# A change to a kernel

A Trainium2 kernel in raw Bass. Each change is traced through the code before it is run; then its result is given, and at the end why.

## The inputs

From the reference program:

~~~python
D_MODEL = 1024
BATCH = 1
SEQ = 256
DEPTH = 1
GRID_W = 64
CTX_LEN = 256
MLSTM_HEADS = 4
MLSTM_DH = 128
MLSTM_W = MLSTM_HEADS * MLSTM_DH
MLSTM_CHUNK = 64
QK_CONV = 3
N_GATES = 4 * MLSTM_HEADS
ATTN_HEADS = 8
KV_HEADS = 2
ATTN_DH = 64
ATTN_W = ATTN_HEADS * ATTN_DH
KV_W = KV_HEADS * ATTN_DH
GQA_GROUP = ATTN_HEADS // KV_HEADS
WINDOW = 128
ATTN_BLOCK = 128
ROPE_BASE = 10000.0
ROPE_AXIS_PAIRS = ATTN_DH // 4
MIX_W = MLSTM_W + ATTN_W
IN_SPLITS = (2 * MLSTM_W, 3 * MLSTM_W, 4 * MLSTM_W, 4 * MLSTM_W + N_GATES,
             4 * MLSTM_W + N_GATES + ATTN_W, 4 * MLSTM_W + N_GATES + ATTN_W + KV_W)
IN_COLS = 4 * MLSTM_W + N_GATES + ATTN_W + 2 * KV_W
D_FF = 2816
FFN_CONV = 3
EPS = 1e-6
DEPTH_2 = 2
N_EVEN = (DEPTH_2 + 1) // 2
N_ODD = DEPTH_2 // 2
CHUNK = 128
Q_BLOCK = 128
RET_HEADS = 8
RET_DK = 64
RET_DV = 64
RET_WIDTH = RET_HEADS * RET_DV
SSD_HEADS = 8
SSD_HEADDIM = 64
SSD_INNER = SSD_HEADS * SSD_HEADDIM
SSD_GROUPS = 2
SSD_STATE = 128
SSD_CONV = 5
def setup_inputs(seed=0):
    out = dict(first_inputs(seed))
    for name, value in second_inputs(seed + 1).items():
        if name != "x":
            out[name + "_2"] = value
    return out
def setup_inputs(seed=0):
    import zlib
    import numpy as np
    out = dict(_drawn_inputs(seed))
    spreads = {}
    factors = {'norm_mix': 8.0,
     'norm_ffn': 6.684,
     'qk_conv_b': 43.503,
     'mlstm_norm': 8.0,
     'attn_sink': 8.0,
     'ffn_conv_b': 8.0,
     'ssd_conv_b_2': 6.353,
     'ssd_d_2': 8.0,
     'ssd_norm_w_2': 7.917,
     'ret_gn_w_2': 8.0,
     'mla_q_norm_w_2': 8.0,
     'mla_kv_norm_w_2': 8.0,
     'final_norm_w_2': 7.741}
    for name, (base, spread) in spreads.items():
        noise = np.random.default_rng([zlib.crc32(name.encode()), seed]).standard_normal(out[name].shape)
        drawn = base * np.exp(spread * noise) if base else spread * noise
        out[name] = jnp.asarray(drawn.astype(out[name].dtype))
    for name, factor in factors.items():
        out[name] = (out[name] * factor).astype(out[name].dtype)
    return out
~~~

## The kernel

This version passes the check below. Parts that the changes do not touch are left out, as marked.

~~~python
from contextlib import ExitStack
import numpy as np
import concourse.bass as bass
from concourse import mybir
from concourse.alu_op_type import AluOpType as ALU
ACT = mybir.ActivationFunctionType
F32 = mybir.dt.float32
F32R = mybir.dt.float32r
AX_X = mybir.AxisListType.X
P = 128
D = 1024
KD = D // P
CTX = LAT = 256
TOK = CTX + LAT
TT = TOK // P
L0, L1 = CTX, TOK
EPS = 1e-6
# ... lines 18 to 33 left out
def constant_tables():
# ... lines 35 to 38 left out
    after = np.where(s <= t, 0.0, NEG)
# ... lines 40 to 48 left out
    tables = (
# ... lines 50 to 52 left out
        {"upto": upto, "since": since, "half_mean": (p[:, None] // 64 == p[None, :] // 64) / 64.0,
# ... lines 54 to 57 left out
        {"ident": np.eye(P), "ones": np.ones((P, P)),
# ... lines 59 to 125 left out
        self.engine, self.sem, self.n = engine, sem, 0
# ... lines 127 to 130 left out
def build(nc, dram, small_at, tables_at, layers=3):
# ... lines 132 to 135 left out
    with ExitStack() as stack:
# ... lines 137 to 147 left out
        fixed = sb("fixed", [P, 3 * P])
# ... lines 149 to 170 left out
        with nc.sbuf_tensor("scratch", [P, 2 * KD * TOK], F32) as scratch:
# ... lines 172 to 178 left out
        bank = [stack.enter_context(nc.psum_tensor(f"bank{i}", [P, 512], F32)) for i in range(3)]
        cond_b = stack.enter_context(nc.psum_tensor("cond_b", [P, 1024], F32))
# ... lines 181 to 198 left out
        (C0, room0), (C1, room1), (C2, room2) = (tables(i) for i in range(3))
        ident, ones, halves = (fixed[:, i * P:(i + 1) * P] for i in range(3))
# ... lines 201 to 247 left out
        v_mean, gn_inv, sq_2 = c(2, 4), c(32), c(512)
# ... lines 249 to 253 left out
        sq_r = [sq_sum[:, :], work[:, 2, :], sq_2, scratch[:, 0:512]]
# ... lines 255 to 267 left out
        att2.update(peak=c(32), nmax=c(32), total=c(32), q_scale=c(2), q_minus=c(2))
        names = [
# ... lines 270 to 281 left out
            "swap_done", "log_ready", "rt_sum", "sd_sum", "rt_s", "rt_e", "rt_p", "rt_o", "rt_y",
            "gn_mid", "gn_inv", "gn_in", "gn_sum", "gn_spread", "gn_std", "gn_act", "gn_done", "dt_cols", "dt_ready", "dt_log", "gn_gate", "sd_t", "sd_tt", "sd_b", "sd_s",
            "sd_arg", "sd_e", "sd_p", "sd_o", "sd_y", "sn_in", "sn_sq", "sn_acc", "sn_sum", "sn_std", "sn_inv", "sn_spread",
# ... lines 285 to 322 left out
        def columns(t0, t1):
            return slice(t0 - 24, t1 - 24) if t0 == L0 else slice(t0, t1)
        late = columns(L0, L1)
# ... lines 326 to 347 left out
        def _(sp):
# ... lines 349 to 354 left out
                sp.dma_start(raw_slot(f, u), source(f, u)).then_inc(full[g % SLOTS], 16)
                if g >= SLOTS and f0.every < SLOTS:
                    load_carried(f0, u0)
                if f.every >= SLOTS:
                    load_carried(f, u)
            def load_ada(k):
                if k - 16 >= SLOTS:
                    sp.wait_ge(s["ada_sum"], sums_after[k - SLOTS + 1])
                sp.dma_start(ada_w[:, k % SLOTS, :], dram[f"ada{k // 48}"][k % 48]).then_inc(ada_full[k % SLOTS], 16)
            def load_carried(f, u):
                if u % f.every == 0 and u < f.carry:
                    for q in range(f.number):
                        load_ada(f.first_ada + u // f.every * f.number + q)
            def load_first_ada(a, b):
                for q in range(a, b):
                    sp.dma_start(first_ada[:, q, :], dram["ada0"][q]).then_inc(first_ada_in[q], 16)
            sp.dma_start(cond_t, dram["cond_t"].rearrange("p (k m) -> p k m", k=KD)).then_inc(s["cond_t_in"], 16)
            load_first_ada(0, 3)
            sp.dma_start(X[:, :, L0:L1], dram["x"]).then_inc(s["x_in"], 16)
            sp.dma_start(X[:, :, 0:L0], dram["ctx"]).then_inc(s["x_in"], 16)
            sp.dma_start(fixed[:, :], dram["table3"]).then_inc(s["fixed_in"], 16)
            load_first_ada(3, 8)
            g = 0
            for name in run:
                f = ph[name]
                if name == "qm":
                    sp.wait_ge(s["cond_ready"], 1)
                    sp.dma_start(cond[:, :, :], dram["cond1"]).then_inc(s["cond_in"], 16)
                for u in range(f.units):
                    load(g)
                    if g == 1:
                        load_first_ada(8, 16)
                    if g == 2:
                        sp.dma_start(room0, dram["table0"]).then_inc(s["tables_in"], 16)
                        sp.dma_start(cond[:, 0, :], dram["cond0"][:, 0, :]).then_inc(s["cond_in"], 16)
                    g += 1
            if layers < 3:
                sp.wait_ge(s["x_ready"], 1)
                if layers == 2:
                    sp.wait_ge(s["taken"], ph["ckv"].first_taken)
                sp.dma_start(dram["out"], X[:, :, L0:L1]).then_inc(s["out_done"], 16)
                sp.wait_ge(s["out_done"], 16)
            else:
                for half in range(2):
                    a, b = half * KD // 2, (half + 1) * KD // 2
                    sp.wait_ge(s["x_ready"], 2 + half)
                    sp.dma_start(dram["out"][:, a:b, :], X[:, a:b, L0:L1]).then_inc(s["out_done"], 16)
                sp.wait_ge(s["out_done"], 32)
        @block.tensor
        def _(pe):
            norms = [0]
            halved = [0]
            h_ready = [0]
            def room(t):
                if t in shared:
# ... lines 410 to 415 stand in the diff
                return pe.matmul(out, w_l, x_h, start=False, stop=last)
            def token_sums(t0, t1, joint=False, halves=False):
                norms[0] += 1
                lat = range(L0 // P, TT)
                cols = [(i, sq_sum, i * P) for i in range(t0 // P, t1 // P)]
                tail = [(i, work[:, 1, i * P:(i + 1) * P]) for i in (lat if joint else range(t0 // P, t1 // P))]
                if norms[0] == 1:
                    tail = []
                if joint:
                    cols += [(i + 2, std, i * P) for i in lat]
                    tail += [(i + 2, work[:, 1, (i - 2) * P:(i - 1) * P]) for i in lat]
                pe.wait_ge(s["sums_in"], norms[0])
                for n, (i, sums, a) in enumerate(cols):
                    last = pe.matmul(bank[5][:, i:i + 1], sums[:, a:a + P], ones[:, 0:1], start=(n == 0),
                                     stop=(not tail and n == len(cols) - 1))
                if halves:
                    halved[0] += 1
                    pe.wait_ge(s["sq_half"], halved[0])
                elif tail:
                    pe.wait_ge(s["squared"], norms[0] * KD)
                for n, (i, squares) in enumerate(tail):
                    if halves and i == L0 // P:
                        pe.wait_ge(s["squared"], norms[0] * KD)
                    if joint and n == 2:
                        pe.wait_ge(s["next_squared"], KD)
                    last = pe.matmul(bank[5][:, i:i + 1], squares, ones[:, 0:1], start=False, stop=(n == len(tail) - 1))
                last.then_inc(s["sum_ready"], 1)
            def spread_inverse(t0, t1, lat=2):
                pe.wait_ge(s["inverse_ready"], norms[0])
                for i in range(t0 // P, t1 // P):
                    late = i >= L0 // P
                    column = inverse[:, i + lat - 2:i + lat - 1] if late else inverse[:, i:i + 1]
                    last = pe.matmul(bank[5][:, i * P:(i + 1) * P], column.to_broadcast([P, P]), ident,
                                     start=True, stop=True)
                last.then_inc(s["inverse_spread"], 1)
            def feature_sums(t0, t1):
                token_sums(t0, t1, halves=t0 < L0 and norms[0] > 0)
                spread_inverse(t0, t1)
            def ada_chunk(q):
                pe.wait_ge(first_ada_in[q], 16)
                k = q % KD
                for g in range(4):
                    last = pe.matmul(bank[3 + q // KD][32 * g:32 * g + 32, 0:LAT], cond_t[:, k, :],
                                     first_ada[:, q, g * LAT:(g + 1) * LAT], start=(k == 0), stop=(k == KD - 1))
                if k == KD - 1:
                    last.then_inc(s["ada_half"], 1)
            def ada_columns(half):
                pe.wait_ge(s["ada_rows"], half + 1)
                picked = ident.rearrange("p (g c) -> p g c", g=4)[:, :, 0:2]
                out = bank[6][:, 16 * half:16 * half + 16].rearrange("p (g j m) -> p j g m", g=4, j=2)
                for j in range(2):
                    last = pe.matmul(out[:, j], ada_rows[:, half, j * P:(j + 1) * P], picked, start=True, stop=True)
                last.then_inc(s["ada_cols"], 1)
            def first_linear(gate):
                f = ph["va_gates"]
# ... lines 471 to 490 left out
            def spread_last(u):
                if u == 4:
                    for i in range(2, TT):
                        last = pe.matmul(bank[5][:, i * P:(i + 1) * P], inverse[:, i:i + 1].to_broadcast([P, P]),
                                         ident, start=True, stop=True)
# ... lines 496 to 500 left out
            def linear(name, t0, t1, K=KD, hi=None, lo=None, M=P, gate=None, after=None, first=0, early=False):
# ... lines 502 to 504 left out
                cols = columns(t0, t1) if name[:-1] in ("up", "down", "out") else slice(t0, t1)
# ... lines 506 to 599 left out
            def gate_rows():
                pe.wait_ge(s["cum_taken"], 1)
                for d in range(2):
                    for i in range(TT):
                        pe.matmul(bank[3 + d][0:MH, i * P:(i + 1) * P], g_bias[:, d, i, :], ident,
                                  start=True, stop=True)
                for d in range(2):
                    for i in range(2):
                        last = pe.matmul(bank[5][0:MH, d * LAT + i * P:d * LAT + (i + 1) * P],
                                         g_cum[:, d, 2 + i, :], ident, start=True, stop=True)
# ... lines 610 to 627 left out
                    f, u, k0, k1, t0 = ph["km"], (c - 4) // 2, c % 2 * 4, c % 2 * 4 + 4, 0
                else:
                    f, u, k0, k1, t0 = ph["qm" if c < 20 else "om"], c % 4, 0, KD, L0
                t = f.first_taken + u
                if k0 == 0:
                    pe.wait_ge(s["split"], 2 * (f.first_unit + u + 1))
                    room(t)
                w_h, w_l = (part_slot(x, f, u, KD) for x in (w_hi, w_lo))
                for k in range(k0, k1):
                    last = three(bank_of(t)[:, 0:TOK - t0], w_h[:, k], w_l[:, k], h_hi[:, k, t0:], h_lo[:, k, t0:],
                                 k == 0, k == KD - 1)
                if k1 == KD:
                    last.then_inc(s["steps"], 1)
            def mixer0():
                m = att0
                def scores(j):
                    p, t = divmod(j, 2)
                    if j:
                        pe.wait_ge(s["att_m"], 2 * j)
                    for e in range(2):
                        r = slice(64 * e, 64 * e + 64)
                        last = pe.matmul(bank[2 + e][:, :], qa[r, p, t * P:(t + 1) * P], ka[r, p // 2, :],
                                         start=True, stop=True)
                    last.then_inc(s["att_s"], 2)
                def turn(a):
                    pe.wait_ge(s["att_e"], a + 1)
                    if a:
                        pe.wait_ge(s["att_pt"], a)
                    for i in range(TT):
                        last = pe.transpose(bank[4][:, i * P:(i + 1) * P], m["prob"][a % 3][:, i * P:(i + 1) * P],
                                            ident)
                    last.then_inc(s["att_t"], 1)
                def values(p):
                    pe.wait_ge(s["att_pt"], 4 * p + 4)
                    if p:
                        pe.wait_ge(s["att_y"], p)
                    else:
                        pe.wait_ge(s["ml_rows"], 1)
                    for i in range(TT):
                        for e in range(2):
                            pe.matmul(bank[5][64 * e:64 * e + 64, 0:LAT], va[:, i, p // 2 * 64:p // 2 * 64 + 64],
                                      m["turned"][(2 * p + e) % 4][:, i, :], start=(i == 0), stop=(i == TT - 1))
                    pe.wait_ge(s["att_inv"], p + 1)
                    for t in range(2):
                        for e in range(2):
                            a = 4 * p + 2 * t + e
                            last = pe.matmul(bank[5][64 * e:64 * e + 64, LAT + t * P:LAT + (t + 1) * P],
                                             m["total"][:, a:a + 1].to_broadcast([P, 64]), ident,
                                             start=True, stop=True)
                    last.then_inc(s["att_o"], 1)
                chunk(0)
                chunk(1)
                pe.wait_ge(s["rope_ready"], 1)
                pe.wait_ge(s["rows_taken"], 1)
                scores(0)
# ... lines 683 to 688 stand in the diff
                    if j >= 2 and j % 2 == 0:
                        values(j // 2 - 1)
                    chunk(c + 1)
# ... lines 692 to 697 stand in the diff
                pe.wait_ge(s["ml_rows"], 1)
                pe.wait_ge(s["conv_act"], 2 * MH)
                for t in range(2):
                    for d in range(2):
                        c = (2 * t + d) * MH
                        last = pe.matmul(bank[1][:, c:c + MH], rows[0:MH, 2 + d, t * P:(t + 1) * P],
                                         ident[0:MH, 0:MH], start=True, stop=True)
                last.then_inc(s["ml_cols"], 1)
                def spread(h):
                    if h == 1:
                        pe.wait_ge(s["ml_em"], 1)
                    if h >= 2:
                        pe.wait_ge(s["ml_e"], h - 1)
                    pe.matmul(bank[h % 2][:, :], ident[0:MH, h:h + 1].to_broadcast([MH, P]), rows[0:MH, 0:2, :],
                              start=True, stop=True).then_inc(s["ml_bcast"], 1)
                def scores(h):
                    if h == 1:
                        pe.wait_ge(s["att_y"], AH // 2)
                    if h >= 2:
                        pe.wait_ge(s["ml_p"], h - 1)
                    for i in range(TT):
                        last = pe.matmul(ml_scores(h)[i // 2][:, (i % 2) * LAT:(i % 2 + 1) * LAT],
                                         km[:, h, i * P:(i + 1) * P], qm[:, h, :], start=True, stop=True)
                    last.then_inc(s["ml_s"], 1)
                def sums(h):
                    pe.wait_ge(s["ml_p"], h + 1)
                    if h in (1, 3):
                        pe.wait_ge(s["ml_h"], h // 2 + 1)
                    for d in range(2):
                        for t in range(2):
                            for i in range(TT):
                                a = 512 * d + t * (MD + 1)
                                last = pe.matmul(ml_sums(h)[:, a:a + MD + 1],
                                                 prob_m[h % 3][:, d * TT + i, t * P:(t + 1) * P], vm[:, i, h, :],
                                                 start=(i == 0), stop=(i == TT - 1))
                    last.then_inc(s["ml_num"], 1)
                spread(0)
                spread(1)
                scores(0)
                scores(1)
                spread(2)
                sums(0)
                spread(3)
                scores(2)
                scores(3)
                sums(1)
# ... lines 744 to 749 stand in the diff
                        last = pe.transpose(bank[4 + h // 2][:, h % 2 * LAT + t * P:h % 2 * LAT + (t + 1) * P],
                                            hm[:, t, h, :], ident)
                    if h % 2:
                        last.then_inc(s["ml_t"], 1)
            def out_first():
                f = ph["out0"]
                order = (4, 5, 6, 7, 0, 1, 2, 3)
                def one(u, k):
                    w_h, w_l = (part_slot(x, f, u, KD)[:, k] for x in (w_hi, w_lo))
                    return three(bank_of(f.first_taken + u)[:, 0:LAT], w_h, w_l, h_hi[:, k, late],
                                 h_lo[:, k, late], k == order[0], k == order[-1])
                def with_attention():
                    pe.wait_ge(s["ya_low"], 1)
                    for u in range(BANKS):
                        pe.wait_ge(s["split"], 2 * (f.first_unit + u + 1))
                        for k in order[:4]:
                            one(u, k)
                def with_mlstm():
                    for u in range(BANKS):
                        for k in order[4:]:
                            if u == 0:
                                pe.wait_ge(s["ml_y"], k + 1)
                            last = one(u, k)
                        last.then_inc(s["steps"], 1)
                return with_attention, with_mlstm
            def attention(m, a0, heads, q, k, v):
                count = 2 * heads
                def scores(a):
                    h, t = head_of(a)
                    if a == 2:
                        pe.wait_ge(s["taken"], ph["out2"].first_taken)
                    if a >= 4:
                        pe.wait_ge(s["att_e"], a0 + a - 3)
                    pe.matmul(score_bank(a)[:, :], q(h)[:, t * P:(t + 1) * P], k(h),
                              start=True, stop=True).then_inc(s["att_s"], 1)
                def turn(a):
                    pe.wait_ge(s["att_p"], a + 1)
                    if a >= 2:
                        pe.wait_ge(s["att_pt"], a0 + a - 1)
                    for i in range(TT):
                        last = pe.transpose(bank[2 + a % 2][:, i * P:(i + 1) * P],
                                            m["prob"][a % 4][:, i * P:(i + 1) * P], ident)
                    last.then_inc(s["att_t"], 1)
                def values(p):
                    pe.wait_ge(s["att_pt"], a0 + 4 * p + 4)
                    if p >= 2:
                        pe.wait_ge(s["att_y"], a0 // 4 + p - 1)
                    for i in range(TT):
                        for e in range(2):
                            h = 2 * p + e
                            last = pe.matmul(bank[4 + p % 2][64 * e:64 * e + 64, 0:LAT], v(h, i),
                                             m["turned"][h % 4][:, i, :], start=(i == 0), stop=(i == TT - 1))
# ... lines 802 to 807 stand in the diff
                        for n in (a + 3, a + 4):
                            if n < count:
                                scores(n)
                    if a % 4 == 1 and a > 4:
                        values(a // 4 - 1)
                values(heads // 2 - 1)
            def mixer1():
                def ret_scores(p):
                    for n, j in enumerate((2, 0, 1)):
                        if p:
                            pe.wait_ge(s["rt_p"], 3 * p - 2 + n)
                        for i in ((j,) if j < 2 else (2, 3)):
                            for e in range(2):
                                r = slice(64 * e, 64 * e + 64)
                                out = bank[3 * e + j][:, (i - 2) * LAT:(i - 1) * LAT] if j == 2 else bank[3 * e + j][:, :]
                                last = pe.matmul(out, t1[r, 4 + p, i * P:(i + 1) * P],
                                                 t1[r, p, L0:L1] if j == 2 else t1[r, p, :], start=True, stop=True)
                        last.then_inc(s["rt_s"], 1)
                def weighted(p, v, taken, out, done, probs):
                    if p >= 2:
                        pe.wait_ge(taken, p - 1)
                    b = bank[out + p % 2]
                    for i in range(TT):
                        for e in range(2):
                            h = 2 * p + e
                            q = probs[h % len(probs)]
                            lat = i >= 2
                            last = pe.matmul(b[64 * e:64 * e + 64, L0 if lat else 0:L1], v[:, i, h * 64:(h + 1) * 64],
                                             q[:, 2, (i - 2) * LAT:(i - 1) * LAT] if lat else q[:, i, :],
                                             start=(i == 0), stop=(i == TT - 1))
                    last.then_inc(done, 1)
                def ret_weighted(p):
                    pe.wait_ge(s["rt_p"], 3 * p + 3)
                    weighted(p, vr, s["rt_y"], 6, s["rt_o"], ra)
                def ssd_weighted(p):
                    pe.wait_ge(s["sd_p"], 6 * p + 6)
                    weighted(p, xt, s["sd_y"], 5, s["sd_o"], ea)
                def spread(q):
                    h, d = divmod(q, 2)
                    if q >= 3:
                        pe.wait_ge(s["sd_e"], q - 2)
                    pe.matmul(decay_bank(q)[:, :], picks[0:40, h:h + 1].to_broadcast([40, P]), grow[0:40, d, :],
                              start=True, stop=True).then_inc(s["sd_b"], 1)
                def ssd_scores(g):
                    for i in range(3):
                        if g:
                            pe.wait_ge(s["sd_p"], 10 + i)
                        if i < 2:
                            last = pe.matmul(bank[i][:, :], t1[:, 20 + g, i * P:(i + 1) * P], t1[:, 22 + g, :],
                                             start=True, stop=True)
                        else:
                            for n in (2, 3):
                                last = pe.matmul(bank[2][:, (n - 2) * LAT:(n - 1) * LAT],
                                                 t1[:, 20 + g, n * P:(n + 1) * P], t1[:, 22 + g, L0:L1],
                                                 start=True, stop=True)
                        last.then_inc(s["sd_s"], 1)
                def group_spread(i):
                    if i >= 2:
                        pe.wait_ge(s["gn_done"], i - 1)
                    for t in range(TT):
                        n = 2 * (TT * i + t)
                        for e in range(2):
                            last = pe.matmul(bank[5 + i % 2][64 * e:64 * e + 64, t * P:(t + 1) * P],
# ... lines 871 to 879 stand in the diff
                    for i in range(TT):
                        n = (TT * d + i) * RH
                        pe.matmul(bank[6 + d][0:32, i * P:(i + 1) * P], sums_flat[:, n:n + 32], ident,
                                  start=True, stop=True)
                        last = pe.matmul(bank[6 + d][32:40, i * P:(i + 1) * P], sums_flat[:, n:n + RH], ident,
                                         start=True, stop=True)
                last.then_inc(s["rows_ready"], 1)
                pe.wait_ge(s["rows_taken"], 2)
                for p in range(RH // 2):
# ... lines 889 to 894 stand in the diff
                    ret_weighted(p)
                ssd_scores(0)
                pe.wait_ge(s["rt_y"], 4)
                spread(2)
# ... lines 899 to 911 stand in the diff
                spread(6)
                group_spread(2)
                spread(7)
                group_spread(3)
                spread(8)
                spread(9)
                spread(10)
                pe.wait_ge(s["gn_done"], 4)
                ssd_weighted(0)
                spread(11)
# ... lines 922 to 930 stand in the diff
                        ssd_weighted(3)
                    if k == 2:
                        pe.wait_ge(s["sn_acc"], 4)
                        for i in range(TT):
                            last = pe.matmul(bank[5][:, i:i + 1], sn_sum[:, i * P:(i + 1) * P], ones[:, 0:1],
                                             start=True, stop=True)
                        last.then_inc(s["sn_sum"], 1)
                    if k == 3:
                        pe.wait_ge(s["sn_inv"], 1)
                        for i in range(TT):
                            last = pe.matmul(bank[5][:, i * P:(i + 1) * P], token_inv[:, i:i + 1].to_broadcast([P, P]),
                                             ident, start=True, stop=True)
                        last.then_inc(s["sn_spread"], 1)
                return rest
            def ssd_prepare(u):
                if u == 0:
                    pe.wait_ge(s["conv_act"], 8 + 8)
                    for i in range(TT):
                        if i >= 2:
                            pe.wait_ge(s["sd_tt"], i - 1)
                        for j in range(4):
                            last = pe.transpose(bank[5 + i % 2][:, j * P:(j + 1) * P],
                                                t1[:, 16 + j, i * P:(i + 1) * P], ident)
                        last.then_inc(s["sd_t"], 1)
                    pe.wait_ge(s["taken"], ph["vr"].first_taken)
                    for i in range(TT):
                        last = pe.matmul(bank[7][:, 16 * i:16 * i + 16], dt_rows[0:16, i * P:(i + 1) * P],
                                         ident[0:16, 0:16], start=True, stop=True)
                    last.then_inc(s["dt_cols"], 1)
                else:
                    pe.wait_ge(s["lf_ready"], 2)
                    cumulate(la, dtmp, (0, 8), RH, bank[7], C1).then_inc(s["cum_ready"], 1)
            def latent_keys(u):
                if u == 0:
                    pe.wait_ge(s["lk_in"], 1)
                    for i in range(TT):
                        last = pe.matmul(bank[6][:, i:i + 1], std[:, i * P:(i + 1) * P], ones[:, 0:1],
                                         start=True, stop=True)
                    last.then_inc(s["lk_sum"], 1)
                if u == 2:
                    pe.wait_ge(s["lk_inv"], 1)
                    for i in range(TT):
                        last = pe.matmul(bank[5][:, i * P:(i + 1) * P], token_inv[:, i:i + 1].to_broadcast([P, P]),
                                         ident, start=True, stop=True)
                    last.then_inc(s["lk_spread"], 1)
            def latent_queries():
                pe.wait_ge(s["lq_in"], 1)
                for i in range(2):
                    last = pe.matmul(bank[7][:, i:i + 1], sq_sum[:, i * P:(i + 1) * P], ones[:, 0:1],
                                     start=True, stop=True)
                last.then_inc(s["lq_sum"], 1)
            def ffn(n, t0, t1):
                feature_sums(t0, t1)
                linear(f"up{n}", t0, t1, gate=next_h(), early=True)
                linear(f"down{n}", t0, t1, K=KF, hi=hidden_hi, lo=hidden_lo,
# ... lines 986 to 1050 left out
        def _(act):
# ... lines 1052 to 1079 left out
            def load_sqrt():
                act.wait_ge(s["fixed_in"], 16)
                act.activation(token_m[:, 0, 7:8], ones[:, 0:1], ACT.Sqrt)
# ... lines 1083 to 1092 left out
            def rms_std(t0, t1, joint=False):
# ... lines 1094 to 1096 left out
                last = act.activation(out[:, a:b], bank[5][:, a:b], ACT.Sqrt, scale=1.0 / D, bias=EPS)
                if joint:
                    last = act.activation(out[:, TT:TT + 2], bank[5][:, TT:TT + 2], ACT.Sqrt, scale=1.0 / D,
                                          bias=EPS * EPS)
# ... lines 1101 to 1107 left out
            def shift_h(n, which, both):
                for k in range(KD):
                    act.wait_ge(s["h_work"], h_count[0] + k + 1)
                    for a, b, m in ([(0, L0, 1)] if both else []) + [(L0, L1, 0)]:
                        last = act.activation(h_hi[:, k, slice(a, b) if both else late], scaled_at(n, k)[:, a:b], ACT.Identity,
                                              bias=mod[:, n % 2, 24 * which + k, m:m + 1])
                    last.then_inc(s["h_round"], 1)
                h_count[0] += KD
            def round_hidden(n, i, t0, t1):
                act.wait_ge(s["hid_in"], KF * n + i + 1)
                act.activation(hidden_hi[:, i, columns(t0, t1)], work[:, i % 3, t0:t1], ACT.Copy).then_inc(s["hid_round"], 1)
            def softplus_part(ready, x):
                act.wait_ge(s["lf_in"], ready)
                chain.then(act.activation(x, x, ACT.Exp))
                act.activation(x, x, ACT.Ln, bias=1.0).then_inc(s["lf_exp"], 1)
            def attention(m, a0, heads, scale, sinks):
                def exps(a):
# ... lines 1125 to 1129 left out
                    e = act.activation(m["prob"][a % 4], src, ACT.Exp, bias=m["nmax"][:, a:a + 1],
                                       scale=scale if sinks else m["q_scale"][:, t:t + 1],
                                       accum_out=m["total"][:, a:a + 1])
                    if sinks:
                        e = act.activation(m["esink"][:, a:a + 1], S("sink")[:, h:h + 1],
                                           ACT.Exp, bias=m["nmax"][:, a:a + 1])
# ... lines 1136 to 1177 left out
            def down_and_both_squares():
                f = ph["down0"]
                act.wait_ge(s["wide_in"], 1)
                chain.then(act.activation(wide[:, :], wide[:, :], ACT.Sqrt))
# ... lines 1182 to 1233 left out
            def mixer0():
                m = att0
                rounds = {3: 2, 5: 1, 7: 1, 9: 1, 11: 1, 15: 2, 16: 1, 17: 1, 18: 1, 19: 1, 20: 1, 21: 1, 22: 1, 23: 1}
                def exps(a):
# ... lines 1238 to 1240 left out
                    act.activation(m["prob"][a % 3], m["masked"][a % 2], ACT.Exp, bias=m["nmax"][:, a:a + 1],
                                   scale=AD ** -0.5, accum_out=m["total"][:, a:a + 1])
                    h = head_of(a)[0]
                    act.activation(m["esink"][:, a:a + 1], S("sink")[:, h:h + 1], ACT.Exp,
                                   bias=m["nmax"][:, a:a + 1]).then_inc(s["att_e"], 1)
# ... lines 1246 to 1283 left out
            for h in range(MH):
# ... lines 1285 to 1290 left out
                for d in range(2):
                    for i in range(2):
                        act.activation(e[:, d * TT + i, :], bank[h % 2][:, d * LAT:(d + 1) * LAT], ACT.Exp, scale=-1.0,
                                       bias=g_bias[:, d, i, h:h + 1])
                for d in range(2):
                    for i in range(2):
                        last = act.activation(e[:, d * TT + 2 + i, :], narg[h % 2][:, d, i, :], ACT.Exp,
                                              bias=g_bias[:, d, 2 + i, h:h + 1])
# ... lines 1299 to 1310 left out
            chain.then(act.activation(sq_m, sq_m, ACT.Sqrt, scale=1.0 / MD, bias=EPS))
# ... lines 1312 to 1343 left out
                                      t1[32 * (q ^ 1):32 * (q ^ 1) + 32, 0:8, L0:L1]).then_inc(s["swap_done"], 16)
                if 14 <= u < 22:
                    act.wait_ge(s["taken"], ph["in1"].first_taken + u - 5)
                    act.activation(t1[:, u - 6, :], t1[:, u - 6, :], ACT.Silu).then_inc(s["gn_act"], 1)
                if u >= 16:
                    act.wait_ge(s["taken"], ph["in1"].first_taken + u + 1)
                    act.activation(t1[:, u, :], conv1[:, u % 2, :], ACT.Silu).then_inc(s["conv_act"], 1)
            softplus_part(2, decay_tmp)
            act.activation(nega, S("a_log"), ACT.Exp).then_inc(s["lf_exp"], 1)
            phase("in1", silu_xbc)
            def keep_xs(i):
                act.wait_ge(s["sd_t"], i + 1)
                act.activation(xt[:, i, :], bank[5 + i % 2][:, :], ACT.Copy).then_inc(s["sd_tt"], 1)
            phase("dt")
            def ssd_prepare(u):
                if u == 0:
                    for i in range(TT):
                        keep_xs(i)
                if u == 1:
                    softplus_part(3, dtmp)
                    act.wait_ge(s["dt_ready"], 1)
                    act.activation(log_dt, log_dt, ACT.Ln).then_inc(s["dt_log"], 1)
            phase("vr", ssd_prepare)
            act.wait_ge(s["log_ready"], 1)
            def ret_decays(h):
                if h >= 5:
                    act.wait_ge(s["rt_o"], (h - 5) // 2 + 1)
                if h >= 3:
                    act.wait_ge(s["rt_sum"], h - 2)
                a = ra[h % 5]
                fwd, bwd = log_r[:, h:h + 1], log_r[:, RH + h:RH + h + 1]
                act.activation(a[:, 0:2, 0:LAT], C1("dist_f", 2), ACT.Exp, scale=fwd)
                act.activation(a[:, 2, :], C1("dist_b"), ACT.Exp, scale=bwd)
                act.activation(a[:, 0:2, L0:L1], C1("far_f", 2), ACT.Exp, scale=fwd)
                act.activation(rb[h % 3], C1("far_b", 2), ACT.Exp, scale=bwd).then_inc(s["rt_e"], 1)
            act.wait_ge(s["steps"], ph["vr"].first_step + 8)
            act.wait_ge(s["conv_act"], 16)
            for h in range(RH):
                ret_decays(h)
            round_next()
            def ssd_decays(q):
                h, d = divmod(q, 2)
                total, e = ea[h % 5], eb[h % 2] if d else ea[h % 5]
                act.wait_ge(s["sd_arg"], q + 1)
                g = decay_bank(q)
                apart = (((total[:, 0, P:TOK], 0, P, TOK), (total[:, 1, L0:L1], 1, L0, L1),
                          (total[:, 2, P:2 * P], 2, L0 + P, L1)) if d == 0 else
                         ((e[:, 0, L0:L1], 0, L0, L1), (total[:, 1, 0:P], 1, 0, P), (e[:, 1, L0:L1], 1, L0, L1),
                          (total[:, 2, 2 * P:3 * P], 3, L0, L0 + P)))
                for out, i, t0, t1_ in apart:
                    act.activation(out, g[:, t0:t1_], ACT.Exp, bias=ngs[:, d, i, h:h + 1])
                for i in range(TT):
                    near = triangle(e, i)
                    last = act.activation(near, near, ACT.Exp, bias=ngs[:, d, i, h:h + 1])
                last.then_inc(s["sd_e"], 1)
# ... lines 1399 to 1405 stand in the diff
            for q in range(3, 2 * RH):
                ssd_decays(q)
                if 8 <= q < 12:
                    round_y(q - 8)
            act.wait_ge(s["sn_sum"], 1)
            act.activation(token_std[:, :], bank[5][:, 0:TT], ACT.Sqrt, scale=1.0 / 512, bias=EPS)\
               .then_inc(s["sn_std"], 1)
            for k in range(4, KD):
                round_y(k)
            h_count[0] += KD
            act.wait_ge(s["sd_y"], 4)
            silu_cond(2)
            out_and_squares("out1", 0, TOK)
            rms_std(0, TOK)
            rounded[0] += 1
            shift_h(1, 1, True)
            silu_gates(1, 0, TOK)
            down_and_squares("down1", 0, TOK, layers > 2)
            if layers == 2:
                return
            act.dma_start(room2, dram["table2"]).then_inc(s["tables_in"], 16)
            rms_std(0, TOK)
            rounded[0] += 1
            shift_h(2, 0, True)
            def key_squares(u):
                if u < 2:
                    act.wait_ge(s["steps"], ph["ckv"].first_step + u + 1)
                    act.activation(work[:, u, :], bank_of(ph["ckv"].first_taken + u)[:, :], ACT.Square)\
                       .then_inc(s["lk_sq"], 1)
            def query_parts(u):
                f = ph["cq"]
                act.wait_ge(s["steps"], f.first_step + u + 1)
                b = bank_of(f.first_taken + u)[:, 0:LAT]
                act.activation(cq_hi[:, u, :], b, ACT.Identity, scale=S("q_norm")[:, u:u + 1])
                if u > 2:
                    act.wait_ge(s["lq_lo"], u - 1)
                act.activation(work[:, 2, u % 2 * LAT:(u % 2 + 1) * LAT] if u else sq_sum[:, 0:LAT], b,
                               ACT.Square).then_inc(s["lq_act"], 1)
                if u == 0:
                    act.wait_ge(s["lk_sum"], 1)
                    act.activation(token_std[:, :], bank[6][:, 0:TT], ACT.Sqrt, scale=1.0 / 256, bias=EPS)\
                       .then_inc(s["lk_std"], 1)
                if u == 3:
                    for i in range(2):
                        act.wait_ge(s["lk_work"], i + 1)
                        act.activation(ckv_hi[:, i, :], ckv[:, i, :], ACT.Copy).then_inc(s["lk_hi"], 1)
                if u == 1:
                    act.wait_ge(s["kpe_in"], 1)
                if u in (1, 2, 4, 5):
                    q = (1, 2, 4, 5).index(u)
                    act.activation(kh[LN:LQ, 4 * q:4 * q + 4, :], kpe[LN:LQ, :].unsqueeze(1).to_broadcast([LR, 4, TOK]),
                                   ACT.Copy).then_inc(s["kpe_done"], 1)
            def query_scale(u):
                if u == 1:
                    act.wait_ge(s["lq_sum"], 1)
                    act.activation(token_std[:, 0:2], bank[7][:, 0:2], ACT.Sqrt, scale=1.0 / 768, bias=EPS)\
# ... lines 1462 to 1538 left out
        def _(dve):
# ... lines 1540 to 1688 left out
            def conv_taps(dst, src, taps, bias, segs):
# ... lines 1690 to 1692 left out
                then(dve.tensor_scalar(dst, src, taps[half], bias, ALU.mult, ALU.add))
# ... lines 1694 to 2000 left out
            def hidden_low(n, i, t0, t1):
                dve.wait_ge(s["hid_round"], KF * n + i + 1)
                low(hidden_lo[:, i, columns(t0, t1)], work[:, i % 3, t0:t1], hidden_hi[:, i, columns(t0, t1)]).then_inc(s["hid_done"], 1)
            def ffn0():
# ... lines 2005 to 2019 left out
                dve.tensor_scalar(wide[:, :], wide[:, :], EPS, None, ALU.add).then_inc(s["wide_in"], 1)
# ... lines 2021 to 2035 left out
            def mixer1():
# ... lines 2037 to 2071 left out
                cs, sn = (C1(x).unsqueeze(1).to_broadcast([P, KD // 2, LAT]) for x in ("cos", "sin"))
# ... lines 2073 to 2094 left out
                then(dve.tensor_tensor(picks, ident[:, 0:RH], ident[:, 32:32 + RH], ALU.add))
# ... lines 2096 to 2124 left out
                def keep_ret(p):
                    dve.wait_ge(s["rt_o"], p + 1)
                    copy(y1[:, p, :], bank[6 + p % 2][:, :]).then_inc(s["rt_y"], 1)
                    dve.wait_ge(s["rt_y"], p + 1)
                    dve.tensor_tensor(sq_r[p], y1[:, p, :], y1[:, p, :], ALU.mult).then_inc(s["gn_in"], 1)
                def decay_arguments(q):
# ... lines 2131 to 2142 left out
                    mask = C1("behind" if d else "ahead").unsqueeze(1).to_broadcast([P, 2, P])
# ... lines 2144 to 2156 left out
                def gate_ssd(p):
                    dve.wait_ge(s["sd_o"], p + 1)
                    y = y1[:, 4 + p, :]
                    dve.scalar_tensor_tensor(out=y, in0=t1[:, 16 + p, :], scalar=S("ssd_d")[:, p:p + 1],
                                             in1=bank[5 + p % 2][:, :], op0=ALU.mult, op1=ALU.add)\
                       .then_inc(s["sd_y"], 1)
                    dve.wait_ge(s["sd_y"], p + 1)
# ... lines 2164 to 2179 left out
                dve.wait_ge(s["gn_std"], 1)
                dve.reciprocal(gn_inv, gn_inv).then_inc(s["gn_inv"], 1)
# ... lines 2182 to 2469 left out
~~~

## The check

Each version is built for the chip and then run in the instruction-level simulator with its race detector on. The run must end, and the outputs must be finite and agree with the reference within bounds. A version can fail by a data race, a semaphore race, a deadlock, NaN or inf, wrong values, a read of memory that it has not written, or a refusal by the build. The simulator fills memory that was never written with NaN and refuses most reads of bytes that still belong to an earlier tile.

## Change 1, to the kernel above

~~~diff
--- before.py
+++ after.py
@@ -410,6 +410,9 @@
                     pe.wait_ge(s["taken"], max(t - 1, shared.start))
                 elif t >= BANKS:
                     pe.wait_ge(s["taken"], t - BANKS + 1)
+            def idle(out, *columns):
+                for n in columns:
+                    pe.matmul(out[:, 0:n], ident, fixed[:, 0:n], start=True, stop=True)
             def three(out, w_h, w_l, x_h, x_l, first, last):
                 pe.matmul(out, w_h, x_h, start=first, stop=False)
                 pe.matmul(out, w_h, x_l, start=False, stop=False)
@@ -683,6 +686,8 @@
                 for j in range(AH):
                     c, n = slot_chunks(j)
                     chunk(c)
+                    if j == 0:
+                        idle(bank[4], 3 * P, 3 * P, 3 * P)
                     turn(2 * j)
                     if j + 1 < AH:
                         scores(j + 1)
@@ -692,6 +697,7 @@
                     turn(2 * j + 1)
                     if n == 3:
                         chunk(c + 2)
+                idle(bank[2], 3 * P, P)
                 values(AH // 2 - 1)
             def mlstm(meanwhile):
                 pe.wait_ge(s["taken"], shared.stop)
@@ -744,6 +750,7 @@
                 sums(2)
                 sums(3)
                 meanwhile()
+                idle(bank[4], 2 * P)
                 pe.wait_ge(s["ml_scaled"], 2)
                 for h in range(MH):
                     for t in range(2):
@@ -802,6 +809,7 @@
                     last.then_inc(s["att_o"], 1)
                 for a in range(4):
                     scores(a)
+                idle(bank[2], 3 * P, P)
                 for a in range(count):
                     turn(a)
                     if a % 2:
@@ -871,9 +879,10 @@
                                              gn_inv[:, n + e:n + e + 1].to_broadcast([P, 64]), ident,
                                              start=True, stop=True)
                     last.then_inc(s["gn_spread"], 1)
+                pe.wait_ge(s["sd_tt"], TT)
+                idle(bank[6], *(6 * (3 * P,)))
                 pe.wait_ge(s["rope_ready"], 2)
                 pe.wait_ge(s["taken"], ph["out1"].first_taken)
-                pe.wait_ge(s["sd_tt"], TT)
                 ret_scores(0)
                 pe.wait_ge(s["cum_taken"], 2)
                 for d in range(2):
@@ -889,6 +898,8 @@
                     if p + 1 < RH // 2:
                         ret_scores(p + 1)
                     else:
+                        pe.wait_ge(s["rt_y"], 2)
+                        idle(bank[7], 3 * P, 3 * P, 2 * P)
                         pe.wait_ge(s["rt_p"], 12)
                         spread(0)
                         spread(1)
@@ -899,13 +910,14 @@
                 pe.wait_ge(s["gn_in"], 4)
                 for i in range(4):
                     for t in range(TT):
-                        n = 2 * (TT * i + t)
-                        last = pe.matmul(bank[5][:, n:n + 2], sq_r[i][:, t * P:(t + 1) * P], C1("half_mean")[:, ::64],
+                        n = 32 * (TT * i + t)
+                        last = pe.matmul(bank[5][:, n:n + 32], sq_r[i][:, t * P:(t + 1) * P], C1("half_mean")[:, ::4],
                                          start=True, stop=True)
                 last.then_inc(s["gn_sum"], 1)
                 spread(3)
                 spread(4)
                 spread(5)
+                idle(bank[6], 3 * P, 3 * P)
                 pe.wait_ge(s["gn_inv"], 1)
                 group_spread(0)
                 group_spread(1)
@@ -922,9 +934,12 @@
                 spread(12)
                 ssd_scores(1)
                 spread(13)
+                idle(bank[6], 3 * P, 3 * P, P)
                 ssd_weighted(1)
                 spread(14)
                 spread(15)
+                pe.wait_ge(s["sd_y"], 1)
+                idle(bank[5], *(6 * (3 * P,)))
                 ssd_weighted(2)
                 def rest(k):
                     if k == 0:
@@ -1399,7 +1414,7 @@
             for q in range(3):
                 ssd_decays(q)
             act.wait_ge(s["gn_sum"], 1)
-            act.activation(gn_inv, bank[5][:, 0:32], ACT.Sqrt, bias=EPS).then_inc(s["gn_std"], 1)
+            act.activation(gn_inv, bank[5][:, ::16], ACT.Sqrt, bias=EPS).then_inc(s["gn_std"], 1)
             def round_y(k):
                 act.wait_ge(s["h_work"], h_count[0] + k + 1)
                 act.activation(h_hi[:, k, :], y1[:, k, :], ACT.Copy).then_inc(s["h_round"], 1)
~~~

### Trace

1. The hunks in order.
- New `idle(out, *columns)`: one PE matmul per entry, `ident` against `fixed[:, 0:n]`, into `out[:, 0:n]`.
- `mixer0`: `idle(bank[4], 3P x3)` at j == 0 after `chunk(c)`, and `idle(bank[2], 3P, P)` after the loop.
- `mlstm`: `idle(bank[4], 2P)` after `meanwhile()`.
- `attention`: `idle(bank[2], 3P, P)` after four scores.
- `mixer1` start: the `sd_tt` wait moves up, then six idles into bank 6.
- `mixer1` p == 3: new wait `rt_y` >= 2, then idles into bank 7.
- Group sums: 32 columns each instead of 2, with a strided ACT read.
- `idle(bank[6])` after `spread(5)` and again after `spread(13)`.
- After `spread(15)`: wait `sd_y` >= 1, then six idles into bank 5.

2. Is the new operand legal? `fixed` is `[P, 3 * P]`, so n = 384 is its full width, and 384 fp32 is 1536 bytes in a 2 KiB bank. All of `fixed` arrives in one DMA, and PE has used `ident` and `ones` long before `mixer0`. Each matmul has start and stop set. The only remaining effect is on what the target bank holds, which each place must answer.

3. `mixer0`, bank 4. The old first writer is `turn(0)`, after `att_e` >= 1; the idle comes before that wait. Who could still read bank 4? `gate_rows` put `bank[3 + d]` there, and PE waits `rows_taken` >= 1 before `scores(0)`. Could a projection unit sit in bank 4? `out_first` keeps open partial sums in all BANKS units while `mlstm` transposes into `bank[4 + h // 2]`, so the linear rotation cannot include 4 or 5. Chunks also run beside `turn`, so their banks exclude 4. The reader of the gate rows is on unprinted lines, but `rows_taken` is the semaphore already relied on for bank 3. Nothing open remains.

4. `mixer0`, bank 2 after the loop. The last `scores(7)` filled banks 2 and 3. The last `turn(15)` waited `att_e` >= 16. `exps` reads `m["masked"]`, an SBUF product of those scores, so the bank reads precede it. The next writers of bank 2 are PE matmuls, and the Trainium skill's TensorE page says MATMULs start and complete in program order. Closed.

5. `mlstm`, bank 4. What lives there after `sums(3)`? `scores(1)` waits `att_y`, so its pair includes bank 5. `ml_sums(h)` spans two banks (columns up to 512 + 129 + 129 = 770). `sums(1)` and `sums(3)` wait for `ml_h` 1 and 2, while `sums(2)` waits only for `ml_p` 3, so it reuses the banks of `scores(2)`. If bank 4 belongs to a score pair only, `sums(3)` has waited `ml_p` >= 4 and it is free. Could `sums(2)` be in a pair containing bank 4, still read by DVE? The assignment is on left-out lines. If that pair is banks 3 and 4, and the out units occupy banks 0 to 3, then `meanwhile()` has already had to guard bank 3 through `ya_low` and `split`, and the idle comes after it. No printed line shows a read left open; this place keeps a small doubt.

6. `attention`, bank 2. Score banks cannot be 2 or 3, since `turn` uses those while scores are outstanding. Old occupants are linear units; `scores(2)` waits `taken` >= `ph["out2"].first_taken`, meaning all earlier units are taken, and the idle follows `scores(3)`. Closed by that wait.

7. `mixer1` start, bank 6. `ssd_prepare` transposed into `bank[5 + i % 2]`, and ACT `keep_xs` reads it and increments `sd_tt` to 4. The moved wait `sd_tt` >= TT = 4 stands before the idles. Moving it among consecutive waits adds no cycle, because ACT produces it inside the vr phase from transposes already issued. `ret_scores(0)` still stands after all three waits.

8. p == 3, bank 7. `ret_weighted(1)` wrote bank 6 + 1 = 7, and `keep_ret(1)` copies it out with `rt_y` reaching 2. `ret_weighted(2)` wrote bank 6. So `rt_y` >= 2 frees bank 7, and the gate rows there were covered by `rows_taken` >= 2. `spread(2)` waits `rt_y` >= 4, so it alone of the first three spreads shares a bank with ret output. Can the new wait deadlock? `rt_o` 2 is already issued. The cycle would need DVE to run `decay_arguments(0)` before `keep_ret(1)`. The DVE loop order is left out. The old code needed `rt_y` 2 only after `spread(0)` and `spread(1)`; nothing printed places the keep that late.

9. Group sums. n = 32·(4i + t): first 0, middle (i=1, t=2) 192, last 480, ending at 512, exactly the bank. `half_mean[:, ::4]` gives 32 columns; entry 0 is column 0 (first half) and entry 16 is column 64 (second half). ACT reads `bank[5][:, ::16]`, 32 values: index 2k is column 32k, index 2k+1 is column 32k+16. `gn_inv[:, n + e]` with n = 2(4i + t) therefore gets the same half means as before. Does the wider write hit a live reader of bank 5? `ret_scores` used bank 3·1+2 = 5, and `rt_p` >= 12 has been waited. Since `group_spread` and the `ssd_weighted` outputs use 5 and 6, the decay banks are elsewhere. The strided fp32 PSUM read is element-aligned. Values are unchanged.

10. Bank 6 after `spread(5)`: its last data was `ret_weighted(2)`, and `rt_y` >= 4 was waited earlier. Bank 6 after `spread(13)`: its last data was `group_spread(3)`, read by `gn_done` 4, which was waited before `ssd_weighted(0)`. `ssd_weighted(1)` writes bank 6 later with start set at i = 0. Both idles are ordered.

11. Bank 5 after `spread(15)`: `ssd_weighted(0)` wrote it, and `gate_ssd(0)` reads it and increments `sd_y` to 1. The new wait is the one `weighted(2)` already made (p - 1 = 1), with no instruction but its `sd_p` wait between, so it adds no cycle. `ssd_weighted(1)` lives in bank 6 and is untouched.

12. Every idle result is overwritten by a later start=True write or never read. The riskiest access is the bank 4 write in `mlstm`, closed by `ml_p` >= 4 or by the guards inside `meanwhile()`; next is the early `rt_y` wait. No certain fault is found, so the forecast is a pass with residual risk of a race or a hang.

Verdict before the run: it passes the check (chance of passing: 87 in 100).

### Result

The version failed with a data race.

~~~text
PsumBankConflict: PSUM bank conflict (core 0): PE WRITE(cond_b) and the earlier DVE READ(cond_b) both use PSUM bank 4, partitions 0-31, and nothing orders them: the earlier instruction is DVE instruction #303 and engine PE is only synchronized with DVE instructions through #295.
Prior Instruction I-14203 : DVE TensorScalarPtr out=[dt.float32@arena_set+19374:[[22528, 128], [1, 128]]] in=[dt.float32@cond_b_set+641:[[1024, 128], [1, 128]], dt.float32@arena_set+12069:[[22528, 128], [1, 1]], dt.float32@arena_set+12206:[[22528, 128], [1, 128]]] op0=AluOpType.mult reverse0=False op1=AluOpType.add reverse1=False apply_transpose=False is_tensor_scalar_addr=False is_scalar_tensor_tensor=True is_tensor_tensor_scan=False negate_second_output=False  update:S[ml_h]++1
Current Instruction I-2176 :  PE Matmult out=[dt.float32@cond_b_set+512:[[1024, 128], [1, 256]]] in=[dt.float32@fixed_set:[[384, 128], [1, 256]], dt.float32@fixed_set:[[384, 128], [1, 128]]] start_tensor_calc=True stop_tensor_calc=True tile_size=(128, 128) tile_position=(0, 0) 
~~~

## Trying a fix

In `mlstm`, the 256-column PE write of `ident` at `cond_b` column 512 is `idle(bank[4], 2 * P)`, which the change added. The DVE read (#303) covers columns 641 to 768 and raises `ml_h`. 641 is 512 + (MD + 1), the d = 1, t = 1 block of an `ml_sums` pair on `cond_b`. PE's last `ml_h` wait is 2, before `sums(3)`; `ml_p` only guards score reads. So the idle precedes the `ml_scaled` wait that protected the transposes into bank 4, and nothing in `meanwhile()` replaced it. The repair is to order the idle after that read. `ml_h` >= MH, likely one increment per head, does so and keeps the idle before the `ml_scaled` wait; placing it below that wait would not fill it. Every other idle already follows a wait covering its bank.

~~~diff
--- before.py
+++ after.py
@@ -751,4 +751,5 @@
                 sums(3)
                 meanwhile()
+                pe.wait_ge(s["ml_h"], MH)
                 idle(bank[4], 2 * P)
                 pe.wait_ge(s["ml_scaled"], 2)
~~~

With `ml_h` at 4, DVE has finished every read of the `ml_sums` pairs, so bank 4 is free for the idle and then the transposes. All four `sums` are issued before the wait, so PE owes DVE nothing there. The count rests on one increment per head, as the waits for 1 and 2 suggest. The remaining risk is a later idle in `mixer1` or `attention` hidden by this fault, chiefly the `rt_y` >= 2 wait. Chance of passing: 86 in 100.

The patched version passed the check.

The run confirms that the read which raises `ml_h` had to precede the idle; the patched version was not run on a chip. The patch cures the fault and gives up the overlap of this idle with the sum reads. "`ml_p` only guards score reads" is false: `sums(h)` waits for it before reading `prob_m`. One increment per head, and "Every other idle already follows a wait covering its bank", rest partly on left-out lines.

## Why change 1 failed

The deciding rule is on the Trainium skill's PSUM page and in the message: two engines that use one PSUM bank in the same 32-partition quadrant need an ordering between them. Before the change, the next writer of bank 4 after `sums(3)` in the printed code was the transpose behind `pe.wait_ge(s["ml_scaled"], 2)`. By that page, on a chip an overlap in time raises an error and mostly corrupts the read; overwriting sums not yet read would also give wrong values.

The trace in hindsight. Step 5 reached the right place, then closed it wrongly. It said "If bank 4 belongs to a score pair only, `sums(3)` has waited `ml_p` >= 4 and it is free", and otherwise leaned on `meanwhile()` having "had to guard bank 3 through `ya_low` and `split`". Neither semaphore is shown to follow `ml_h`; the guard was inferred from the passing code's need for one.

The printed code gave the test. `sums(3)` only starts the last sums, and `last.then_inc(s["ml_num"], 1)` lets readers begin afterwards, while PE's waits on `ml_h` stop short of the four heads. So "No printed line shows a read left open" in step 5 was no ground for closing the place: no printed wait covers the reads of the last sums, and the lines that read them and that give each head its banks are left out. Step 5 itself computed that sums span two banks, and `cond_b` is the printed `[P, 1024]` PSUM tensor, declared straight after banks 0 to 2.

Step 12 repeated the false closure with `ml_p` >= 4, which shows that scores were read and `prob_m` is ready, not that sums were read. It also gave a pass despite calling this the riskiest access.

To carry over. When a filler matmul is placed ahead of a wait, find the last accesses of its PSUM bank by other engines in the same quadrants, reads and writes alike, including readers of matmuls just issued, and name a wait already passed that covers them. A wait on another product that is not shown to follow those accesses, or a guard merely supposed in a helper, does not close it.
